# A change to a kernel

A Trainium2 kernel in Tile. Each change is traced through the code before it is run; then its result is given, and at the end why.

## The inputs

From the reference program:

~~~python
D_MODEL = 1024
BATCH = 1
SEQ = 1024
DEPTH = 2
N_MIXERS = 2
N_LRU = (DEPTH + 1) // 2
N_FOX = DEPTH // 2
D_RNN = D_MODEL
LRU_BLOCKS = 16
LRU_BLOCK_DIM = D_RNN // LRU_BLOCKS
CONV_WIDTH = 4
LRU_C = 8.0
N_HEADS = 16
HEAD_DIM = D_MODEL // N_HEADS
Q_BLOCK = 128
D_FF = 4 * D_MODEL
EPS = 1e-6
NEG_INF = -1e30
kernel_name = "hawk_fox_interleaved_trunk"
_drawn_inputs = setup_inputs
def setup_inputs(seed: int = 0) -> dict:
    key = jax.random.key(seed)
    ks = jax.random.split(key, 20)
    f32 = jnp.float32
    nrm = lambda k, shape, fan_in: jax.random.normal(k, shape, f32) * (fan_in ** -0.5)
    a0 = jax.random.uniform(ks[12], (N_LRU, D_RNN), f32, minval=0.9, maxval=0.999)
    return {
        "x": jax.random.normal(ks[0], (BATCH, SEQ, D_MODEL), f32),
        "mix_norm": 1.0 + 0.02 * jax.random.normal(ks[1], (DEPTH, D_MODEL), f32),
        "mlp_norm": 1.0 + 0.02 * jax.random.normal(ks[2], (DEPTH, D_MODEL), f32),
        "mlp_w1": nrm(ks[3], (DEPTH, D_MODEL, D_FF), D_MODEL),
        "mlp_w2": nrm(ks[4], (DEPTH, D_FF, D_MODEL), D_FF),
        "lru_w_in": nrm(ks[5], (N_LRU, D_MODEL, 2 * D_RNN), D_MODEL),
        "lru_conv_w": nrm(ks[6], (N_LRU, CONV_WIDTH, D_RNN), CONV_WIDTH),
        "lru_conv_b": 0.02 * jax.random.normal(ks[7], (N_LRU, D_RNN), f32),
        "lru_w_r": nrm(ks[8], (N_LRU, LRU_BLOCKS, LRU_BLOCK_DIM, LRU_BLOCK_DIM), LRU_BLOCK_DIM),
        "lru_b_r": 0.1 * jax.random.normal(ks[9], (N_LRU, LRU_BLOCKS, LRU_BLOCK_DIM), f32),
        "lru_w_i": nrm(ks[10], (N_LRU, LRU_BLOCKS, LRU_BLOCK_DIM, LRU_BLOCK_DIM), LRU_BLOCK_DIM),
        "lru_b_i": 0.1 * jax.random.normal(ks[11], (N_LRU, LRU_BLOCKS, LRU_BLOCK_DIM), f32),
        "lru_lambda": jnp.log(a0) - jnp.log1p(-a0),
        "lru_w_out": nrm(ks[13], (N_LRU, D_RNN, D_MODEL), D_RNN),
        "fox_w_in": nrm(ks[14], (N_FOX, D_MODEL, 3 * D_MODEL + N_HEADS), D_MODEL),
        "fox_b_f": jax.random.uniform(ks[15], (N_FOX, N_HEADS), f32, minval=1.0, maxval=6.0),
        "fox_q_gain": 1.0 + 0.02 * jax.random.normal(ks[16], (N_FOX, HEAD_DIM), f32),
        "fox_k_gain": 1.0 + 0.02 * jax.random.normal(ks[17], (N_FOX, HEAD_DIM), f32),
        "fox_w_out": nrm(ks[18], (N_FOX, D_MODEL, D_MODEL), D_MODEL),
    }
def setup_inputs(seed=0):
    import zlib
    import numpy as np
    out = dict(_drawn_inputs(seed))
    spreads = {}
    factors = {'mix_norm': 4.195,
     'lru_b_r': 5.683,
     'lru_b_i': 3.745,
     'fox_q_gain': 8.0,
     'fox_k_gain': 8.0,
     'mlp_norm': 3.873}
    for name, (base, spread) in spreads.items():
        noise = np.random.default_rng([zlib.crc32(name.encode()), seed]).standard_normal(out[name].shape)
        drawn = base * np.exp(spread * noise) if base else spread * noise
        out[name] = __import__('jax').numpy.asarray(drawn.astype(out[name].dtype))
    for name, factor in factors.items():
        out[name] = (out[name] * factor).astype(out[name].dtype)
    return out
~~~

## The kernel

This version passes the check below. Parts that the changes do not touch are left out, as marked.

~~~python
from contextlib import ExitStack, contextmanager
import concourse.bass as bass
import concourse.tile as tile
from concourse import mybir
from concourse.masks import make_identity
from concourse._compat import with_exitstack
F32 = mybir.dt.float32
F32R = mybir.dt.float32r
AF = mybir.ActivationFunctionType
ALU = mybir.AluOpType
PSUM = bass.MemoryType.PSUM
DRAM = bass.MemoryType.DRAM
P = 128
# ... lines 14 to 17 left out
def tile_trunk(
    ctx: ExitStack,
# ... lines 20 to 25 left out
    lru_w_in: bass.AP,
    lru_conv_w: bass.AP,
    lru_conv_b: bass.AP,
    lru_w_r: bass.AP,
    lru_b_r: bass.AP,
    lru_w_i: bass.AP,
# ... lines 32 to 40 left out
):
    nc = tc.nc
    S = x.shape[1]
    D = x.shape[2]
    FF = mlp_w1.shape[2]
    NH = fox_b_f.shape[1]
    HD = D // NH
    HPT = P // HD
    KT = D // P
    TT = S // P
    H = S // 2
    HB = H // P
    NCH = FF // D
    HALVES = (slice(0, H), slice(H, S))
    const = ctx.enter_context(tc.tile_pool(name="const", bufs=1))
    dram = ctx.enter_context(tc.tile_pool(name="dram", bufs=1, space=DRAM))
# ... lines 57 to 77 stand in the diff
    ones_h = const.tile([P, P], F32R, name="ones_h")
    pcol = const.tile([P, 2 * P], F32, name="pcol")
    sp8 = const.tile([P, 2, KT], F32, name="sp8")
    eps = const.tile([P, 1], F32, name="eps")
    nc.gpsimd.memset(eps, EPS)
    rho = const.tile([P, S], F32, name="rho")
    unit = const.tile([P, 1], F32, name="unit")
    nc.gpsimd.memset(unit, 1.0)
    x_sp = dram.tile([KT, P, S], F32, name="x_sp")
    o_sp = dram.tile([KT, P, S], F32, name="o_sp")
    c_sp = dram.tile([NH, 6, S], F32, name="c_sp")
    def split_w(raw):
        wh = now["w"].tile([P, KT, P], F32R, tag="wh", name="wh", bufs=2)
        wl = now["w"].tile([P, KT, P], F32R, tag="wl", name="wl", bufs=2)
        nc.scalar.copy(wh, raw)
        nc.gpsimd.tensor_tensor(wl, raw, wh.bitcast(F32), ALU.subtract)
        return wh, wl
    def load_w(w2d, r0, c0):
        raw = now["w"].tile([P, KT, P], F32, tag="raw", name="raw", bufs=2)
        nc.sync.dma_start(
            raw, w2d[r0:r0 + D, c0:c0 + P].rearrange("(k p) n -> p k n", p=P)
        )
        return split_w(raw)
    def project(ps, w, acts, hf):
        wh, wl = w
        sl = HALVES[hf]
        n = len(acts)
        for k, (xh, xl) in enumerate(acts):
            nc.tensor.matmul(ps, wh[:, k, :], xh[:, sl], start=k == 0, stop=False)
            nc.tensor.matmul(ps, wl[:, k, :], xh[:, sl], start=False, stop=False)
            nc.tensor.matmul(ps, wh[:, k, :], xl[:, sl], start=False, stop=k == n - 1)
    def split_to(hi, lo, src):
        nc.scalar.copy(hi, src)
        nc.vector.tensor_tensor(lo, src, hi.bitcast(F32), ALU.subtract)
    def pair_tiles(pool, tag):
        return [
            (
                pool.tile([P, S], F32R, tag=f"{tag}h{k}", name=f"{tag}h{k}"),
                pool.tile([P, S], F32R, tag=f"{tag}l{k}", name=f"{tag}l{k}"),
            )
            for k in range(KT)
# ... lines 119 to 125 left out
    def sumsq_add(ssq, src, first, hf, tmp):
        acc = ssq[:, HALVES[hf]]
        if first:
            nc.scalar.activation(acc, src, AF.Square)
        else:
            sq = tmp("sq")
            nc.scalar.activation(sq, src, AF.Square)
            nc.gpsimd.tensor_tensor(acc, acc, sq, ALU.add)
    def rsqrt(dst, v, bias, tmp, table):
        t = tmp("rs")
        with tc.issue_after(table):
            nc.scalar.activation(t, v, AF.Ln, bias=bias)
            nc.scalar.activation(dst, t, AF.Exp, scale=-0.5)
        t = tmp("rs")
        nc.scalar.activation(t, dst, AF.Square)
        nc.vector.scalar_tensor_tensor(t, v, bias, t, ALU.add, ALU.mult)
        nc.vector.tensor_scalar(t, t, -0.5, 1.5, ALU.mult, ALU.add)
        nc.vector.tensor_tensor(dst, dst, t, ALU.mult)
# ... lines 144 to 147 left out
    def mean_bcast(sq, ones, tmp, tag="mn"):
        sh = tmp("sh", F32R)
        sl = tmp("sl", F32R)
        split_to(sh, sl, sq)
        ps = bank(tag)
        nc.tensor.matmul(ps, ones, sh, start=True, stop=False)
        nc.tensor.matmul(ps, ones, sl, start=False, stop=True)
        return ps
    def norm_rho(ssq, hf, tmp, tag="mn"):
        sl = HALVES[hf]
        ps = mean_bcast(ssq[:, sl], ones_d, tmp, tag)
        rsqrt(rho[:, sl], ps, eps, tmp, ln_exp_table().ins)
    def temps(pool, share={}, **bufs):
        def tmp(name, dt=F32):
            tag = share.get(name, name)
            return pool.tile([P, H], dt, tag=tag, name=f"t_{name}", bufs=bufs.get(tag, 1))
        return tmp
    cols = {}
# ... lines 166 to 172 stand in the diff
        tmp = temps(st, sq=2)
        xt = []
        def load_x(hf):
            for t in range(hf * HB, (hf + 1) * HB):
                xt.append(st.tile([P, D], F32, name=f"xt{t}"))
                nc.sync.dma_start(xt[t], x[0, t * P:(t + 1) * P, :])
        prows = []
        for i in range(2):
            prows.append(st.tile([P, P], F32, name=f"prow{i}"))
            nc.vector.memset(prows[i], 0.0)
        n_rows = [0, 0]
        def rows(i, name, *aps):
            cols[name] = i * P + n_rows[i]
            c0 = 0
            for ap in aps:
                n, w = ap.shape
# ... lines 189 to 191 left out
        def to_columns(i):
            ps = bank("mn")
            nc.tensor.transpose(ps[:, :P], prows[i], ident)
            nc.vector.tensor_copy(pcol[:, i * P:(i + 1) * P], ps[:, :P])
        def col(name, k=0):
            c = cols[name] + k
            return pcol[:, c:c + 1]
        rows(0, "mix", mix_norm.rearrange("l (k p) -> (l k) p", p=P))
        load_x(0)
        to_columns(0)
        first_w = [load_w(lru_w_in[0], 0, c0) for c0 in (D, 0)]
        load_x(1)
        rows(1, "mlp", mlp_norm.rearrange("l (k p) -> (l k) p", p=P))
        rows(1, "cw", lru_conv_w[0].rearrange("j (k p) -> (j k) p", p=P))
        rows(1, "cb", lru_conv_b[0].rearrange("(k p) -> k p", p=P))
        rows(1, "br", lru_b_r[0].rearrange("(k j) d -> k (j d)", j=HPT))
        rows(1, "bi", lru_b_i[0].rearrange("(k j) d -> k (j d)", j=HPT))
# ... lines 209 to 211 left out
        cst = st.tile([P, 2, P], F32, name="cst")
        nc.vector.memset(cst[:, 0, :], 1.0 / D)
# ... lines 214 to 219 left out
        def lru_rates():
# ... lines 221 to 224 left out
            s4 = st.tile([P, KT], F32, name="s4")
            nc.vector.scalar_tensor_tensor(s1, lam, -1.0, lam, ALU.mult, ALU.min)
            nc.scalar.activation(s1, s1, AF.Sigmoid)
            nc.vector.tensor_scalar(s2, s1, -1.0, 2.0, ALU.mult, ALU.add)
            nc.vector.reciprocal(s2, s2)
            nc.vector.tensor_tensor(s2, s2, s1, ALU.mult)
            nc.vector.tensor_tensor(s3, s2, s2, ALU.mult)
            n_terms = 10
            nc.vector.memset(s4, 2.0 / (2 * n_terms - 1))
            for j in range(n_terms - 2, -1, -1):
                nc.vector.tensor_tensor(s4, s4, s3, ALU.mult)
                nc.vector.tensor_scalar(s4, s4, 1.0, 2.0 / (2 * j + 1), ALU.mult, ALU.add)
            nc.vector.tensor_tensor(s4, s4, s2, ALU.mult)
            nc.vector.tensor_scalar(s1, lam, -1.0, 0.0, ALU.mult, ALU.max)
            nc.vector.tensor_tensor(s4, s4, s1, ALU.add)
            nc.vector.tensor_scalar(sp8[:, 0, :], s4, 8.0, None, ALU.mult)
            nc.vector.tensor_scalar(sp8[:, 1, :], s4, -8.0, None, ALU.mult)
        ssq = st.tile([P, S], F32, name="ssq")
        for hf in range(2):
            sl = HALVES[hf]
            xk = []
            for k in range(KT):
                ps = bank(("tp", "sc", "pv", "tp", "sc")[k % 5])
# ... lines 248 to 252 left out
                gain_split(acts[k], ps, col("mix", k), sl)
                xk.append(st.tile([P, H], F32, tag="xk", name="xk", bufs=2 * KT))
                nc.vector.tensor_copy(xk[k], ps)
                sumsq_add(ssq, xk[k], k == 0, hf, tmp)
                nc.sync.dma_start(x_sp[k][:, sl], xk[k])
            norm_rho(ssq, hf, tmp)
            if hf == 0:
                to_columns(1)
                lru_rates()
        for v, r0 in ((1.0, 0), (-1.0, 4)):
            rows_v = st.tile([NH, 2, S], F32, tag="pm", name="pm", bufs=2)
            nc.gpsimd.memset(rows_v, v)
            nc.scalar.dma_start(c_sp[:, r0:r0 + 2], rows_v)
# ... lines 266 to 276 stand in the diff
            nc.vector.tensor_tensor(t, a, b, ALU.subtract)
            return t
        yield "p1", x11
        yield "p2", x21
        t1 = made(x12, x11)
        yield "p5", t1
        t2 = made(x22, t1)
        yield "p6", t2
# ... lines 285 to 301 stand in the diff
            if p == "p6":
                a21, a22, a11 = raw(21, u), raw(22, u), raw(11, u)
                s1 = total("s1", a21, a22, ALU.add)
                s2 = total("s2", s1, a11, ALU.subtract)
                kept[u] = s1, s2, total("s3", a11, a21, ALU.subtract)
                return s2
            if p in ("p5", "p7"):
                return kept[u][0 if p == "p5" else 2]
            if p == "p3":
                a12 = raw(12, u)
                nc.vector.tensor_tensor(a12, a12, kept[u][1], ALU.subtract)
                return a12
            return raw({"p1": 11, "p2": 12, "p4": 22}[p], u)
# ... lines 315 to 321 stand in the diff
                banks[p] = new_banks(("p1", "p2", "p5").index(p))
            else:
                banks[p] = banks["p5" if p == "p3" else "p1"]
# ... lines 325 to 333 stand in the diff
                    for q in range(nd):
                        c = (ii * nd + q) * P
                        wh, wl = w[:, 0, c:c + P], w[:, 1, c:c + P]
                        ps = banks[p][q]
                        go = dict(skip_group_check=not fresh)
                        nc.tensor.matmul(ps, wh, x[:, 0], start=fresh and i == 0, stop=False, **go)
                        nc.tensor.matmul(ps, wl, x[:, 0], start=False, stop=False, **go)
# ... lines 341 to 390 stand in the diff
                    nh, kh = blk // 10 - 1, blk % 10 - 1
                    r, c = (kh * NP + 2 * u) * P, (4 * g + 2 * nh) * P
                    return w1[r:r + 2 * P, c:c + 2 * P].rearrange("(i p) n -> p i n", p=P)
                def store(p, q, t):
                    nc.sync.dma_start(hid[2 * g + q][PRODUCTS.index(p)], t)
                def hidden(key, q, c, hf):
                    t = hp.tile([P, H], F32, tag="h", name="h", bufs=8)
                    nc.vector.scalar_tensor_tensor(
                        t, c, 0.0, rho[:, HALVES[hf]], ALU.max, ALU.mult
# ... lines 400 to 402 left out
                def evict(p, q, ps):
                    if p in ("p1", "p6", "p5"):
                        held[p, q] = t = hp.tile([P, H], F32, tag="cp", name="cp", bufs=6)
# ... lines 406 to 408 left out
                        hidden(21, q, ps, 0)
                    else:
                        t = held[{"p2": "p1", "p7": "p5", "p3": "p6"}[p], q]
                        nc.vector.tensor_tensor(t, ps, t, ALU.add)
                        hidden({"p2": 11, "p7": 22, "p3": 12}[p], q, t, p != "p2")
                    if p == "p4":
# ... lines 415 to 429 stand in the diff
                    nh, kh = blk // 10 - 1, blk % 10 - 1
                    j = NP * ch + u
# ... lines 432 to 441 stand in the diff
                        "p4": ((1, 0, True),),
                    }[p]:
                        d = q + n * NP
                        xd = xs[d][:, HALVES[hf]]
# ... lines 446 to 453 stand in the diff
            def tmp(name, dt=F32):
                return lp.tile([P, S], dt, tag=name, name=f"l_{name}", bufs=1 + (name == "g"))
            graws = []
# ... lines 457 to 508 stand in the diff
                a2 = tmp("a2")
                nc.scalar.activation(a2, rg, AF.Square)
                nc.vector.scalar_tensor_tensor(th, a2, 1.0, th, ALU.add, ALU.mult)
                nc.scalar.activation(th, th, AF.Sqrt)
                nc.gpsimd.tensor_tensor(ig, ig, xc, ALU.mult)
                nc.vector.tensor_tensor(ig, ig, th, ALU.mult)
                hs = tmp("hs")
# ... lines 516 to 522 stand in the diff
    def operands():
        now["a"] = a_st.enter_context(scope("a1", "right"))
        acts2.extend(pair_tiles(now["a"], "a"))
    def fin0(p, d, hf, xd, tmp):
        sl = HALVES[hf]
        gain_split(acts2[d], xd, col("mix", KT + d), sl)
# ... lines 529 to 541 stand in the diff
        mask = fp.tile([P, H], F32, name="mask")
        nc.gpsimd.memset(mask, 0.0)
        nc.gpsimd.affine_select(
            out=mask[:, H - P:], in_=mask[:, H - P:], compare_op=ALU.is_ge, fill=NEG,
            base=0, pattern=[[-1, P]], channel_multiplier=1,
        )
        gqk = fp.tile([P, 1], F32, name="gqk")
        nc.vector.tensor_copy(gqk, col("qkg"))
        nc.vector.tensor_scalar(gqk[:HD], gqk[:HD], HD ** -0.5, None, ALU.mult)
        table = ln_exp_table().ins
        def head_norm(ps, gain, hf):
            n = tmp("hn")
            nc.vector.tensor_tensor(n, ps, rho[:, HALVES[hf]], ALU.mult)
# ... lines 555 to 558 left out
            rsqrt(f, pm, eps, tmp, table)
            nc.vector.scalar_tensor_tensor(n, n, gain, f, ALU.mult, ALU.mult)
            return n
        def query_key(h):
            raw = now["w"].tile([P, KT, P], F32, tag="raw", name="raw", bufs=2)
            for j in range(2):
                c0 = j * D + h * HD
                nc.sync.dma_start(
                    raw[:, :, j * HD:(j + 1) * HD],
                    fox_w_in[0][:, c0:c0 + HD].rearrange("(k p) n -> p k n", p=P),
                )
            w = split_w(raw)
            q1, q2, k1, k2 = (
                fp.tile([np_, S], F32R, tag=n, name=n, bufs=3)
                for n, np_ in (("q1", P), ("q2", HD + 4), ("k1", P), ("k2", HD + 4))
            )
            def half(hf):
                sl = HALVES[hf]
                ps = bank("pj")
                project(ps, w, acts2, hf)
                n = head_norm(ps, gqk, hf)
                nc.scalar.copy(q1[:HD, sl], n[:HD])
                nc.vector.tensor_tensor(
                    q2[:HD, sl], n[:HD], q1[:HD, sl].bitcast(F32), ALU.subtract
                )
                nc.scalar.copy(k1[HD:, sl], n[HD:])
                nc.vector.tensor_tensor(
                    k1[:HD, sl], n[HD:], k1[HD:, sl].bitcast(F32), ALU.subtract
                )
                nc.sync.dma_start(q1[HD:, sl].bitcast(F32), q1[:HD, sl].bitcast(F32))
                nc.sync.dma_start(k2[:HD, sl].bitcast(F32), k1[HD:, sl].bitcast(F32))
            return (q1, q2, k1, k2), half
        def values(p):
            w = load_w(fox_w_in[0], 0, 2 * D + p * P)
            V = [fp.tile([P, TT, 2, HD], F32R, tag="v", name="v", bufs=4) for j in range(HPT)]
            def half(hf):
# ... lines 595 to 604 left out
                src = pt.rearrange("p (b j d) -> p b j d", b=HB, j=HPT)
# ... lines 606 to 609 left out
        def softmax_rows(head, i):
# ... lines 611 to 616 left out
            for c0, c1 in zip(cuts, cuts[1:]):
# ... lines 618 to 620 left out
                ks = slice(c0, c0 + nn)
# ... lines 622 to 657 left out
        def weigh_values(po, V, pt, b2, first, last):
            for n, bo in enumerate((1, 0)):
                vb = V[:, 2 * b2 + bo].rearrange("p a d -> p (a d)")
                for m, src in enumerate(pt):
                    nc.tensor.matmul(
                        po[:, :2 * P], vb, src[:, n].rearrange("p u q -> p (u q)"),
                        start=first and n == 0 and m == 0, stop=last and n == 1 and m == 1,
                    )
        def put_out(h, g, po):
            lo = fp.tile([HD, 2 * P], F32, tag="lo", name="lo", bufs=2)
            nc.scalar.copy(lo, po[HD:, :2 * P])
            o = fp.tile([HD, 2 * P], F32, tag="o", name="o", bufs=2)
            nc.vector.tensor_tensor(o, po[:HD, :2 * P], lo, ALU.add)
            nc.sync.dma_start(
                o_sp[h // HPT, (h % HPT) * HD:(h % HPT + 1) * HD, g * 2 * P:(g + 1) * 2 * P], o
            )
        os_ = pair_tiles(now["a"], "a")
        def load_out(p):
            for sl in HALVES:
                o = tmp("hn")
                nc.sync.dma_start(o, o_sp[p][:, sl])
                split_to(os_[p][0][:, sl], os_[p][1][:, sl], o)
        heads, vals = {}, {}
        halves = {}
        def decay_rows(h):
            _, q2, _, k2 = heads[h]
            nc.sync.dma_start(q2[HD:, :].bitcast(F32), c_sp[h, 2:6])
            nc.sync.dma_start(k2[HD:, :].bitcast(F32), c_sp[h, 0:4])
        def decay():
            raw = now["w"].tile([P, KT, P], F32, tag="raw", name="raw", bufs=2)
            nc.vector.memset(raw, 0.0)
            nc.sync.dma_start(
                raw[:, :, :NH], fox_w_in[0][:, 3 * D:].rearrange("(k p) n -> p k n", p=P)
            )
            Q = 32
            w = now["w"].tile([P, KT, P], F32R, tag="wh", name="wf", bufs=2)
            nc.scalar.copy(w, raw)
            nc.gpsimd.tensor_tensor(
                w[:, :, Q:Q + NH], raw[:, :, :NH], w[:, :, :NH].bitcast(F32), ALU.subtract
            )
# ... lines 698 to 704 stand in the diff
                    for m in range(2):
                        nc.tensor.matmul(
                            ps, w[:, k, :], a2[m][:, sl],
                            start=k == 0 and m == 0, stop=k == KT - 1 and m == 1,
                        )
                nc.scalar.copy(z[:, sl], ps[Q:Q + NH])
                nc.vector.tensor_tensor(z[:, sl], ps[:NH], z[:, sl], ALU.add)
            nc.vector.tensor_tensor(z, z, rho[:NH], ALU.mult)
            nc.vector.tensor_scalar(z, z, 1.0, col("bf")[:NH], ALU.mult, ALU.add)
            lf = row("lf")[:NH]
            nc.vector.scalar_tensor_tensor(lf, z, -1.0, z, ALU.mult, ALU.min)
            sig = nc.scalar.activation(lf, lf, AF.Sigmoid)
            with tc.issue_after(sig.ins):
                nc.scalar.activation(lf, lf, AF.Ln, scale=-1.0, bias=1.0)
            t = ln_exp_table().ins
            nc.vector.scalar_tensor_tensor(z, z, 0.0, lf, ALU.min, ALU.add)
            nc.vector.tensor_tensor_scan(
                lf, unit[:NH].to_broadcast([NH, S]), z, 0.0, ALU.mult, ALU.add
            )
            chi, clo = row("chi", F32R)[:NH], row("clo", F32R)[:NH]
            split_to(chi, clo, lf)
            nc.sync.dma_start(c_sp[:, 2], chi.bitcast(F32))
            nc.sync.dma_start(c_sp[:, 3], clo.bitcast(F32))
            return t
        def prepare(h, step):
            if h >= NH:
                return
            if step == 0:
                heads[h], halves["qk"] = query_key(h)
                if h > 1:
                    decay_rows(h)
            if step < 2:
                halves["qk"](step)
            else:
                p, hf = divmod(h + 1, HPT)
                if p < NH // HPT:
                    if hf == 0:
                        vals[p], halves["v"] = values(p)
                    halves["v"](hf)
        groups = [(h, g) for h in range(NH) for g in range(TT // 2)]
        rows_of = {}
        def scores(i):
            if i < len(groups):
                h, g = groups[i]
                rows_of[i] = [softmax_rows(heads[h], 2 * g + u) for u in range(2)]
        waiting = None
        def finish(w):
            if w is not None:
                h, g, b2, po, pt = w
# ... lines 754 to 765 stand in the diff
        scores(0)
        for i, (h, g) in enumerate(groups):
            for step in range(3):
                if g == PREP_AT[step] and (h > 0 or step == 2):
                    prepare(h + 1, step)
            if h == NH - 1 and g == 1:
                for p in range(KT - 1):
                    load_out(p)
            scores(i + 1)
            Es = rows_of.pop(i)
            po = bank("pv")
            for b2 in range(g + 1):
                pt = transpose_rows(Es, b2, b2 == g)
                finish(waiting)
# ... lines 780 to 785 stand in the diff
        late.append((d, hf, xd))
        if p not in ("p3", "p4"):
# ... lines 788 to 794 stand in the diff
            nc.scalar.copy(y, ps)
            nc.sync.dma_start(
                out[0, HALVES[hf], d * P:(d + 1) * P].rearrange("(b p) n -> p b n", p=P),
                y.rearrange("p (b n) -> p b n", b=HB),
            )
    mlp(1, units, fin1, lambda: None, lambda tmp: None)
_INS = [
    "x", "mix_norm", "mlp_norm", "mlp_w1", "mlp_w2", "lru_w_in", "lru_conv_w", "lru_conv_b",
    "lru_w_r", "lru_b_r", "lru_w_i", "lru_b_i", "lru_lambda", "lru_w_out", "fox_w_in",
    "fox_b_f", "fox_q_gain", "fox_k_gain", "fox_w_out",
]
def kernel(**inputs):
# ... lines 807 to 813 left out
    for name in _INS:
        a = _np.ascontiguousarray(inputs[name])
        arrays[f"in_{name}_dram"] = a
        args.append(
            nc.dram_tensor(
                f"in_{name}_dram", a.shape, _mybir.dt.from_np(a.dtype), kind="ExternalInput"
            ).ap()
        )
    shape = tuple(inputs["x"].shape)
    args.append(nc.dram_tensor("out_0_dram", shape, F32, kind="ExternalOutput").ap())
# ... lines 824 to 827 left out
~~~

## The check

Each version is built for the chip and then run in the instruction-level simulator with its race detector on. The run must end, and the outputs must be finite and agree with the reference within bounds. A version can fail by a data race, a semaphore race, a deadlock, NaN or inf, wrong values, a read of memory that it has not written, or a refusal by the build. The simulator fills memory that was never written with NaN and refuses most reads of bytes that still belong to an earlier tile. Tile gives a tile its slot at its first write; tiles of one tag take their slots in the order in which the code first writes them, while other ready work may be reordered; a deadlock over slots is found when the kernel is built. The race detector takes semaphore waits and drains, with what follows from them, as order. Queue order serves between TensorE's matmuls and transposes, except in the row-tile case below; on another engine it does not order a compute instruction's write after an earlier compute instruction's read, whatever the distance. It also counts as data races, when nothing orders them, two engines on one PSUM bank and 32-partition quadrant, reads included; two matmuls from different row tiles of one tiling mode into one bank and quadrant; and two Pool instructions in which different Q7 cores both read or both write the same 16 partitions, the cores being counted from each operand's start partition. A wait on an engine's compute instruction covers its earlier compute instructions. Most reads of SBUF or PSUM bytes last written under another tensor's name are refused, padding included.

## Change 1, to the kernel above

~~~diff
--- before.py
+++ after.py
@@ -57,21 +57,19 @@
     def scope(name, side=None):
         return tc.tile_pool(name=name, bufs=1, side=side, reuse_waits="tile")
     now = {}
+    psum = ctx.enter_context(tc.tile_pool(name="psum", bufs=1, space=PSUM))
+    BANKS = {"pj": (0, 1), "sc": (2, 3), "tp": (4, 5), "mn": (6,), "pv": (7,),
+             "out": (0, 1, 2, 3, 6, 7, 4, 5)}
+    taken = {}
+    def bank(tag):
+        if isinstance(tag, str):
+            n = taken[tag] = taken.get(tag, -1) + 1
+            tag = BANKS[tag][n % len(BANKS[tag])]
+        return psum.tile([P, H], F32, tag=f"b{tag}", name=f"ps_b{tag}", bufs=1)
     @contextmanager
-    def stage(name, **banks):
-        with ExitStack() as st:
-            pool = tc.tile_pool(name=f"ps_{name}", bufs=1, space=PSUM, reuse_waits="tile")
-            saved = dict(now)
-            now.update(psum=st.enter_context(pool), banks=banks)
-            now.update(w=st.enter_context(scope(f"w_{name}")))
+    def weights(name):
+        with scope(f"w_{name}") as now["w"]:
             yield
-        now.clear()
-        now.update(saved)
-    PLAIN = {"pj": 2, "sc": 2, "tp": 2, "mn": 1, "pv": 1}
-    def bank(tag):
-        return now["psum"].tile(
-            [P, H], F32, tag=tag, name=f"ps_{tag}", bufs=now["banks"].get(tag, 1)
-        )
     ident = const.tile([P, P], F32, name="ident")
     make_identity(nc, ident)
     ones_d = const.tile([P, P], F32R, name="ones_d")
@@ -166,7 +164,7 @@
     nc.scalar.preload_act_table_set("natural_log_exp_and_others")
     ops_st = ctx.enter_context(ExitStack())
     first_st = ctx.enter_context(ExitStack())
-    first_st.enter_context(stage("first", **PLAIN))
+    first_st.enter_context(weights("first"))
     apool = first_st.enter_context(scope("a0"))
     acts = pair_tiles(apool, "a")
     with scope("start") as st:
@@ -266,11 +264,20 @@
     PRODUCTS = ("p1", "p2", "p6", "p5", "p7", "p3", "p4")
     NP = KT // 2
     turn, sets = [0], [0]
-    def split_unit(pool, tag, bufs, src, sub=None):
-        hl = pool.tile([P, 2, H], F32R, tag=tag, name=tag, bufs=bufs)
+    def split_unit(pool, tag, bufs, src, sub=None, hl=None):
+        if hl is None:
+            hl = pool.tile([P, 2, H], F32R, tag=tag, name=tag, bufs=bufs)
         nc.scalar.copy(hl[:, 0], src)
         (sub or nc.vector).tensor_tensor(hl[:, 1], src, hl[:, 0].bitcast(F32), ALU.subtract)
         return hl
+    def raw_unit(src):
+        t = now["w"].tile([P, H], F32, tag="raw", name="wraw", bufs=6)
+        nc.sync.dma_start(t.rearrange("p (i n) -> p i n", n=src.shape[2]), src)
+        return t
+    def weight_unit(src):
+        turn[0] += 1
+        eng = nc.gpsimd if turn[0] % 7 in (0, 2, 4, 6) else nc.vector
+        return split_unit(now["w"], "whl", 5, src, eng)
     def operand_sums(tile, x11, x12, x21, x22):
         def made(a, b):
             t = tile()
@@ -285,17 +292,14 @@
         yield "p7", made(x22, x12)
         yield "p3", x22
         yield "p4", made(x21, t2)
-    def strassen(nd, load, right, evict, n_raw, n_hl, n_s):
-        wp = now["w"]
+    def strassen(nd, load, right, evict, sp, n_s, behind=None):
         ni = 4 // nd
         nu = NP // ni
         kept = {}
         def raw(blk, u):
-            t = wp.tile([P, H], F32, tag="raw", name="wraw", bufs=n_raw)
-            nc.sync.dma_start(t.rearrange("p (i n) -> p i n", i=ni), load(blk, u))
-            return t
+            return raw_unit(load(blk, u))
         def total(tag, a, b, op):
-            t = wp.tile([P, H], F32, tag=tag, name=tag, bufs=n_s)
+            t = sp.tile([P, H], F32, tag=tag, name=tag, bufs=n_s)
             nc.vector.tensor_tensor(t, a, b, op)
             return t
         def left(p, u):
@@ -315,7 +319,7 @@
         def new_banks(n):
             n_sets = 8 // nd
             s = (sets[0] + min(n, n_sets - 1)) % n_sets
-            return [bank(f"g{s * nd + q}") for q in range(nd)]
+            return [bank(s * nd + q) for q in range(nd)]
         banks = {}
         for p in PRODUCTS:
             if p in ("p1", "p2", "p5"):
@@ -325,9 +329,7 @@
             fresh = p in ("p1", "p2", "p5")
             for u in range(nu):
                 src = left(p, u)
-                turn[0] += 1
-                eng = nc.gpsimd if turn[0] % 7 in (0, 2, 4, 6) else nc.vector
-                w = split_unit(wp, "whl", n_hl, src, eng)
+                w = weight_unit(src)
                 for ii in range(ni):
                     i = u * ni + ii
                     x = right(p, i)
@@ -341,50 +343,84 @@
                         nc.tensor.matmul(ps, wh, x[:, 1], start=False, stop=i == NP - 1, **go)
             for q in range(nd):
                 evict(p, q, banks[p][q])
+            if p == "p1" and behind:
+                behind()
         sets[0] += min(3, 8 // nd - 1)
     def mixer_out(name, w2d, ys, g0, close):
         tu = ops_st.enter_context(scope(f"tu_{name}"))
-        units = {p: [None] * NP for p in PRODUCTS}
+        units = {
+            p: [
+                tu.tile([P, 2, H], F32R, name=f"u{p}{i}") if i < NP - 1 or p == "p1" else None
+                for i in range(NP)
+            ]
+            for p in PRODUCTS
+        }
         ssq = rho
-        def prepare(pool, tp, i, xs):
-            b = {}
-            for (a, hf), xd in xs.items():
-                b[a, hf] = tp.tile([P, H], F32, tag="b", name="b", bufs=4)
-                nc.scalar.activation(
-                    b[a, hf], xd, AF.Identity, scale=col("mlp", g0 + i + a * NP)
-                )
-            new = lambda: tp.tile([P, H], F32, tag="t", name="t", bufs=3)
-            for p, src in operand_sums(new, b[0, 0], b[0, 1], b[1, 0], b[1, 1]):
-                units[p][i] = split_unit(pool, f"u{p}{i}", 1, src)
-        with scope(f"tp_{name}", "right") as tp:
-            tmp = temps(tp, {"sh": "b", "sl": "b", "rs": "t"}, b=4, t=3)
-            with stage(name, **PLAIN):
-                for i in range(NP):
-                    xs = {}
-                    for a in range(2):
-                        d = i + a * NP
-                        w = load_w(w2d, 0, d * P)
-                        for hf in range(2):
-                            sl = HALVES[hf]
-                            xd = tp.tile([P, H], F32, tag="x", name="x", bufs=4)
-                            nc.sync.dma_start(xd, x_sp[d][:, sl])
-                            ps = bank(("pj", "sc")[hf])
-                            project(ps, w, ys, hf)
-                            nc.vector.tensor_tensor(xd, ps, xd, ALU.add)
-                            nc.sync.dma_start(x_sp[d][:, sl], xd)
-                            sumsq_add(ssq, xd, d == 0, hf, tmp)
-                            xs[a, hf] = xd
-                    if i < NP - 1:
-                        prepare(tu, tp, i, xs)
+        order = [i + a * NP for i in range(NP) for a in range(2)]
+        ND = 3
+        with scope(f"tp_{name}") as tp:
+            tmp = temps(tp)
+            xs, begun, last = {}, {}, None
+            def prepare(i):
+                for (a, hf), xd in xs.items():
+                    nc.scalar.activation(
+                        xd, xd, AF.Identity, scale=col("mlp", g0 + i + a * NP)
+                    )
+                new = lambda: tp.tile([P, H], F32, tag="t", name="t", bufs=3)
+                for p, src in operand_sums(new, xs[0, 0], xs[0, 1], xs[1, 0], xs[1, 1]):
+                    if units[p][i] is None:
+                        units[p][i] = last.tile([P, 2, H], F32R, name=f"u{p}{i}")
+                    split_unit(None, None, None, src, hl=units[p][i])
+            def begin(d):
+                ws = []
+                for u in range(2):
+                    r = u * NP * P
+                    ws.append(weight_unit(raw_unit(
+                        w2d[r:r + NP * P, d * P:(d + 1) * P].rearrange("(k p) n -> p k n", p=P)
+                    )))
+                ps = [bank("out") for hf in range(2)]
+                begun[d] = ws, ps
                 for hf in range(2):
-                    norm_rho(ssq, hf, tmp)
-            prepare(ops_st.enter_context(scope(f"tv_{name}")), tp, NP - 1, xs)
-        close()
+                    out_part(d, hf, range(KT - 1))
+            def out_part(d, hf, ks):
+                ws, ps = begun[d]
+                for k in ks:
+                    w, c = ws[k // NP], k % NP * P
+                    wh, wl = w[:, 0, c:c + P], w[:, 1, c:c + P]
+                    yh, yl = (y[:, HALVES[hf]] for y in ys[k])
+                    nc.tensor.matmul(ps[hf], wh, yh, start=k == 0, stop=False)
+                    nc.tensor.matmul(ps[hf], wl, yh, start=False, stop=False)
+                    nc.tensor.matmul(ps[hf], wh, yl, start=False, stop=k == KT - 1)
+            for d in order[:ND]:
+                begin(d)
+            for n, d in enumerate(order):
+                if n >= ND:
+                    begin(d)
+                a, i = divmod(d, NP)
+                for hf in range(2):
+                    sl = HALVES[hf]
+                    xd = tp.tile([P, H], F32, tag="x", name="x", bufs=4)
+                    nc.sync.dma_start(xd, x_sp[d][:, sl])
+                    out_part(d, hf, [KT - 1])
+                    nc.vector.tensor_tensor(xd, begun[d][1][hf], xd, ALU.add)
+                    nc.sync.dma_start(x_sp[d][:, sl], xd)
+                    sumsq_add(ssq, xd, d == 0, hf, tmp)
+                    xs[a, hf] = xd
+                if n % 2:
+                    if i == NP - 1:
+                        close()
+                        last = ops_st.enter_context(scope(f"tv_{name}", "right"))
+                    prepare(i)
         return units
     hid = [dram.tile([7, P, H], F32, name=f"hid{j}") for j in range(FF // (2 * P))]
     def mlp(layer, units, final, between, after):
         w1, w2 = mlp_w1[layer], mlp_w2[layer]
-        with stage(f"m1{layer}"), scope(f"h{layer}") as hp:
+        with scope(f"s{layer}") as sp, scope(f"h{layer}") as hp:
+            sets[0] = 1
+            def norm():
+                for hf in range(2):
+                    norm_rho(rho, hf, lambda n, dt=F32: hp.tile(
+                        [P, H], dt, tag="t", name=f"t_{n}", bufs=6), hf)
             for g in range(FF // (4 * P)):
                 held, h = {}, {}
                 def load(blk, u):
@@ -415,15 +451,15 @@
                         new = lambda: hp.tile([P, H], F32, tag="t", name="t", bufs=6)
                         for o, src in operand_sums(new, *(h[k, q] for k in (11, 12, 21, 22))):
                             store(o, q, src)
-                strassen(2, load, lambda p, i: units[p][i], evict, 6, 5, 2)
+                strassen(2, load, lambda p, i: units[p][i], evict, sp, 2, None if g else norm)
         ops_st.close()
         between()
-        with stage(f"m2{layer}"), scope(f"x{layer}") as xp:
-            xs = []
-            for d in range(KT):
-                xd = xp.tile([P, S], F32, name=f"x{d}")
-                nc.sync.dma_start(xd, x_sp[d])
-                xs.append(xd)
+        with scope(f"t{layer}") as tp, scope(f"x{layer}") as xp, scope(f"q{layer}") as sp2:
+            xs = [xp.tile([P, S], F32, name=f"x{d}") for d in range(KT)]
+            sets[0] = 0
+            def load_x(n, hf):
+                for d in range(n * NP, (n + 1) * NP):
+                    nc.sync.dma_start(xs[d][:, HALVES[hf]], x_sp[d][:, HALVES[hf]])
             tmp = temps(xp, {"sh": "sq", "sl": "sq", "rs": "sq"}, sq=3)
             for ch in range(NCH):
                 def load(blk, u):
@@ -432,10 +468,12 @@
                     r = (4 * (j // 2) + 2 * kh + j % 2) * P
                     return w2[r:r + P, nh * H:(nh + 1) * H].rearrange("(i p) n -> p i n", p=P)
                 def right(p, i):
-                    t = now["w"].tile([P, H], F32, tag="traw", name="traw", bufs=6)
+                    t = tp.tile([P, H], F32, tag="traw", name="traw", bufs=6)
                     nc.sync.dma_start(t, hid[NP * ch + i][PRODUCTS.index(p)])
-                    return split_unit(now["w"], "thl", 6, t)
+                    return split_unit(tp, "thl", 6, t)
                 def evict(p, q, ps):
+                    if ch == q == 0 and p in ("p1", "p2", "p6", "p7"):
+                        load_x(*{"p1": (0, 0), "p2": (0, 1), "p6": (1, 1), "p7": (1, 0)}[p])
                     for n, hf, done in {
                         "p1": ((0, 0, False),), "p2": ((0, 0, True),), "p6": ((0, 1, False),),
                         "p5": ((1, 1, False),), "p7": ((1, 1, True),), "p3": ((0, 1, True),),
@@ -446,8 +484,9 @@
                         nc.vector.tensor_tensor(xd, ps, xd, ALU.add)
                         if done and ch == NCH - 1:
                             final(p, d, hf, xd, tmp)
-                strassen(4, load, right, evict, 7, 6, 4)
-            after(tmp)
+                    if p == "p3" and q == 3 and ch == NCH - 1:
+                        after(tmp)
+                strassen(4, load, right, evict, sp2, 4)
     with ExitStack() as ys_st:
         ys = pair_tiles(ys_st.enter_context(scope("ys", "right")), "b")
         with scope("lru") as lp:
@@ -457,52 +496,15 @@
             for i in range(2):
                 graws.append(lp.tile([P, 2, P], F32, name=f"graw{i}"))
                 nc.gpsimd.memset(graws[i], 0.0)
-            for c in range(KT):
-                wx = load_w(lru_w_in[0], 0, D + c * P) if c else first_w[0]
-                graw = graws[c % 2]
-                for gi, gw in enumerate((lru_w_r, lru_w_i)):
-                    for j in range(HPT):
-                        js = slice(j * HD, (j + 1) * HD)
-                        nc.sync.dma_start(graw[js, gi, js], gw[0, c * HPT + j])
-                wg = load_w(lru_w_in[0], 0, c * P) if c else first_w[1]
-                gh = lp.tile([P, 2, P], F32R, tag="gh", name="gh", bufs=2)
-                gl = lp.tile([P, 2, P], F32R, tag="gl", name="gl", bufs=1)
-                split_to(gh, gl, graw)
-                xp = lp.tile([P, 3 + S], F32, tag="xp", name="xp", bufs=1)
-                nc.gpsimd.memset(xp[:, 0:3], 0.0)
-                for hf in range(2):
-                    ps = bank("pj")
-                    project(ps, wx, acts, hf)
-                    nc.vector.tensor_tensor(
-                        xp[:, 3 + hf * H:3 + (hf + 1) * H], ps, rho[:, HALVES[hf]], ALU.mult
-                    )
-                g = tmp("g")
-                for hf in range(2):
-                    ps = bank("sc")
-                    project(ps, wg, acts, hf)
-                    nc.vector.tensor_tensor(g[:, HALVES[hf]], ps, rho[:, HALVES[hf]], ALU.mult)
-                nc.scalar.activation(g, g, AF.Gelu_apprx_tanh)
-                xc = tmp("xc")
-                nc.vector.tensor_scalar(
-                    xc, xp[:, 0:S], col("cw", c), col("cb", c), ALU.mult, ALU.add
-                )
-                for j in range(1, 4):
-                    nc.vector.scalar_tensor_tensor(
-                        xc, xp[:, j:j + S], col("cw", j * KT + c), xc, ALU.mult, ALU.add
-                    )
-                xch, xcl = tmp("xch", F32R), tmp("xcl", F32R)
-                split_to(xch, xcl, xc)
-                gates = []
-                for gi, bias in enumerate(("br", "bi")):
-                    gt = tmp(bias)
+            def gates(c, xc, xch, xcl, g, gh, gl):
+                rg, ig = (tmp(bias) for bias in ("br", "bi"))
+                for gi, (gt, bias) in enumerate(((rg, "br"), (ig, "bi"))):
                     for sl in HALVES:
                         ps = bank("tp")
                         nc.tensor.matmul(ps, gh[:, gi, :], xch[:, sl], start=True, stop=False)
                         nc.tensor.matmul(ps, gl[:, gi, :], xch[:, sl], start=False, stop=False)
                         nc.tensor.matmul(ps, gh[:, gi, :], xcl[:, sl], start=False, stop=True)
                         nc.scalar.activation(gt[:, sl], ps, AF.Sigmoid, bias=col(bias, c))
-                    gates.append(gt)
-                rg, ig = gates
                 th = tmp("th")
                 nc.scalar.activation(th, rg, AF.Tanh, scale=sp8[:, 0, c:c + 1])
                 nc.scalar.activation(rg, rg, AF.Exp, scale=sp8[:, 1, c:c + 1])
@@ -516,7 +518,49 @@
                 nc.vector.tensor_tensor_scan(hs, rg, ig, 0.0, ALU.mult, ALU.add)
                 nc.vector.tensor_tensor(g, g, hs, ALU.mult)
                 split_to(ys[c][0], ys[c][1], g)
+            conv = None
+            for c in range(KT):
+                wx = load_w(lru_w_in[0], 0, D + c * P) if c else first_w[0]
+                graw = graws[c % 2]
+                for gi, gw in enumerate((lru_w_r, lru_w_i)):
+                    for j in range(HPT):
+                        js = slice(j * HD, (j + 1) * HD)
+                        nc.sync.dma_start(graw[js, gi, js], gw[0, c * HPT + j])
+                wg = load_w(lru_w_in[0], 0, c * P) if c else first_w[1]
+                xp = lp.tile([P, 3 + S], F32, tag="xp", name="xp", bufs=1)
+                nc.gpsimd.memset(xp[:, 0:3], 0.0)
+                for hf in range(2):
+                    ps = bank("pj")
+                    project(ps, wx, acts, hf)
+                    nc.vector.tensor_tensor(
+                        xp[:, 3 + hf * H:3 + (hf + 1) * H], ps, rho[:, HALVES[hf]], ALU.mult
+                    )
+                if conv:
+                    gates(*conv)
+                gh = lp.tile([P, 2, P], F32R, tag="gh", name="gh", bufs=2)
+                gl = lp.tile([P, 2, P], F32R, tag="gl", name="gl", bufs=1)
+                split_to(gh, gl, graw)
+                xc = tmp("xc")
+                nc.vector.tensor_scalar(
+                    xc, xp[:, 0:S], col("cw", c), col("cb", c), ALU.mult, ALU.add
+                )
+                for j in range(1, 4):
+                    nc.vector.scalar_tensor_tensor(
+                        xc, xp[:, j:j + S], col("cw", j * KT + c), xc, ALU.mult, ALU.add
+                    )
+                xch, xcl = tmp("xch", F32R), tmp("xcl", F32R)
+                split_to(xch, xcl, xc)
+                g = tmp("g")
+                for hf in range(2):
+                    ps = bank("sc")
+                    project(ps, wg, acts, hf)
+                    nc.vector.tensor_tensor(g[:, HALVES[hf]], ps, rho[:, HALVES[hf]], ALU.mult)
+                nc.scalar.activation(g, g, AF.Gelu_apprx_tanh)
+                conv = c, xc, xch, xcl, g, gh, gl
+            gates(*conv)
         first_st.close()
+        mw_st = ctx.enter_context(ExitStack())
+        mw_st.enter_context(weights("m0"))
         units = mixer_out("b0", lru_w_out[0], ys, 0, ys_st.close)
     a_st = ctx.enter_context(ExitStack())
     acts2, begun = [], set()
@@ -529,13 +573,11 @@
         sumsq_add(rho, xd, hf not in begun, hf, tmp)
         begun.add(hf)
         nc.sync.dma_start(x_sp[d][:, sl], xd)
-    def rho0(tmp):
-        for hf in range(2):
-            norm_rho(rho, hf, tmp, f"g{(sets[0] + 1) % 2 * 4 + hf}")
-    mlp(0, units, fin0, operands, rho0)
+    mlp(0, units, fin0, operands, lambda tmp: norm_rho(rho, 1, tmp, 2))
+    mw_st.close()
     PT_BUFS = 3
     PREP_AT = (0, 1, 3)
-    with stage("fox", **PLAIN), scope("fox") as fp:
+    with weights("fox"), scope("fox") as fp:
         tmp = temps(fp, {"rs": "sh", "hf": "sl"}, hn=2, sq=2, sh=2)
         zero = fp.tile([P, 1], F32, name="zero")
         nc.gpsimd.memset(zero, 0.0)
@@ -698,7 +740,9 @@
             def row(name, dt=F32):
                 return fp.tile([P, S], dt, tag="E", name=name, bufs=4)
             z = row("z")[:NH]
-            for hf in range(2):
+            for hf in (1, 0):
+                if hf == 0:
+                    norm_rho(rho, 0, tmp)
                 sl = HALVES[hf]
                 ps = bank("pj")
                 for k, a2 in enumerate(acts2):
@@ -754,12 +798,13 @@
                 weigh_values(po, vals[h // HPT][h % HPT], pt, b2, b2 == 0, b2 == g)
                 if b2 == g:
                     put_out(h, g, po)
-        for hf in range(2):
-            prepare(0, hf)
+        heads[0], first_qk = query_key(0)
+        first_qk(1)
+        table = decay()
+        first_qk(0)
         vals[0], first_v = values(0)
         for hf in range(2):
             first_v(hf)
-        table = decay()
         for hf in range(2):
             prepare(1, hf)
             decay_rows(hf)
@@ -780,6 +825,7 @@
                 waiting = (h, g, b2, po, pt)
         finish(waiting)
         load_out(KT - 1)
+    mw_st.enter_context(weights("m1"))
     units = mixer_out("b1", fox_w_out[0], os_, KT, a_st.close)
     late = []
     def fin1(p, d, hf, xd, tmp):
@@ -788,7 +834,7 @@
             return
         while late:
             d, hf, xd = late.pop(0)
-            ps = bank(f"g{(sets[0] + 1) % 2 * 4 + d % 4}")
+            ps = bank(d % 4)
             for b in range(HB):
                 nc.tensor.transpose(ps[:, b * P:(b + 1) * P], xd[:, b * P:(b + 1) * P], ident)
             y = tmp("sq")
~~~

### Trace

1. The hunks, in order.
 - `stage` with per-stage PSUM pools becomes one pool `psum`, tags `b0`..`b7`, `bufs=1`, with `bank` rotating over `BANKS`; `weights` sets `now["w"]` only.
 - First stage: `weights("first")`.
 - `split_unit` gains `hl`; `raw_unit` (6 × 2 KiB) and `weight_unit` (`whl`, 5 × 4 KiB) are new.
 - `strassen` takes `sp`, `n_s`, `behind`; its banks become integers.
 - `mixer_out` is rewritten: `begin`/`out_part`, `ND = 3`, scaling in place, units in `tu`/`tv`.
 - `mlp`: norm behind p1; `x` loads by halves; pools `s`, `t`, `q`; `after` at p3.
 - LRU: `gates` runs one column late.
 - Fox: half 1 first, half 0 normalised inside `decay`. `fin1` uses `bank(d % 4)`.

2. PSUM pool. Eight tags of `[P, H]` F32, 2 KiB each, fill eight banks exactly. `pj` 0,1; `sc` 2,3; `tp` 4,5; `mn` 6; `pv` 7 keep the old counts 2,2,2,1,1. Strict alternation can differ from "any free slot" if one bank is held across two later calls. The visible calls (`project` then evict, gates) release in order. The `softmax_rows` and transpose bodies are left out, so their holding pattern cannot be read; two tiles used alternately would behave as before.

3. Does `now["w"]` ever name a closed pool? w_first serves through the LRU loop. Then m0 opens after `first_st.close()`, `mw_st.close()` precedes `weights("fox")`, and m1 is entered after the fox block. Each use follows an entry. Left side: w_m0, tu, tp (closed), s0, h0 (closed), tu closed by `ops_st.close()`, then t0, x0, q0, then w_m0. Right side: ys closed by `close()`, tv, tv closed, a1. Both are last in, first out.

4. `mixer_out`, weights. `begin` for three columns makes six `whl` tiles against five slots. Does the sixth wait for ever? `ws[0]` of the first column serves k 0..3, all inside `begin`'s `range(KT - 1)`. Only `ws[1]` waits for k = 7. At the sixth tile, `ws[0]` of column 0 is free once its matmuls end, and they precede it. At n = 3 two more are needed; `ws[1]` of column 0 ended at n = 0, and `ws[0]` of columns 4 and 1 are also done. No cycle.

5. `mixer_out`, banks. "out" is 0,1,2,3,6,7,4,5. The three begun columns take 0,1 / 2,3 / 6,7; n = 3 takes 4,5; n = 4 takes 0,1, read at n = 0. n = 7 takes 4,5, read at n = 3. Sixteen calls return the counter to a multiple of 8, so b1 starts at bank 0 too. Each accumulation has one `start` (k = 0) and ends at k = 7. Can another open group clear its bits? The Trainium skill's PSUM page says first_mm clears the 2 KiB bank in the quadrants written; every open group owns a whole bank, so no.

6. Shapes. w2d piece: `[P, 4, 128]`, n = 128, i = 4, 512 in all. `c = k % NP * P` selects block k of unit `k // NP`. w1 piece `[P, 2, 256]`; w2 piece `[P, 1, 512]`. All fill `raw`.

7. `xd` is read by the `x_sp` store and `sumsq_add`, then overwritten by Identity with `scale`. Is that write ordered after the DMA's read? They are accesses to one tile with known regions, so the write-after-read edge is generated with a semaphore. `x` has 4 slots, exactly four live per pair; the next pair's first load waits for `prepare`'s readers, all earlier in code. `t` has 3: t1, t2, p7's, then p4's in t1's slot. The first `sumsq_add` is order[0] = 0, where `d == 0` overwrites `rho`.

8. Units. For i < 3 and for p1 at 3 the tile is in `tu` (22 tiles); the other six come from `last`, opened before `prepare(3)` after `close()`. All `out_part` calls of n = 7 precede `close()`, so `ys` has no later reader.

9. Space at the mixer, in bytes. const: 3 × 512 + 1024 + 64 + 32 + 4096 + 32 = 6784. tu 90112. w 12288 + 20480 = 32768. tp: x 8192, t 6144, sq 2048 = 16384. Right: 16 × 4096 = 65536. Sum 211584 against about 208 KiB: about 1,200 left. The b1 case has the same right side, since `os_` shares the tags of `acts2`. MLP first part: 6784 + 32768 + 90112 + 24576 + 12288 + 40960 = 207488. Second part: 6784 + 32768 + 36864 + 32768 + 6144 + 24576 + 65536 = 205440. All fit on the printed tiles, the first one narrowly.

10. Norm behind p1. `sets[0] = 1`, nd = 2: p1 banks 2,3; p2 4,5; p5 6,7. The norm uses 0,1, free. Group 1 has sets 4, so p1 takes 0,1 after the norm's readers. Does an eviction read `rho` too early? p1's goes to `held`; `hidden` is first used by p2, after `behind()`. Lines 406 to 408 are partly unseen, but `hidden(21, q, ps, 0)` closes them and block 21 is p6's. The norm takes eight `t` tiles over six slots, each freed by earlier code.

11. Second part. `xs` tiles get a slot at their first half load. p1 loads (0,0) and uses it; p2 loads (0,1), used by p6; p6 loads (1,1), used by p5; p7 loads (1,0), used by p4. Every half has a load before its first read.
 Banks at ch = 3: sets 3, p1 on 4..7, p5 on 0..3, p3 on 0..3.

12. `after` runs at p3, q = 3. Half 1 is finished by p7 (n = 1) and p3 (n = 0), so all eight squares are in `rho` half 1. `bank(2)` waits for the p3, q = 2 eviction, earlier in code. p4 is on 4..7. Half 0 remains a sum until fox.

13. `fin1` at p3, q = 0 drains `late` into banks 0..3 while p3's q = 1..3 still hold theirs. Is that a cycle? The transpose into `b1` waits for the add of q = 1, which is on VectorE, needs only its own matmuls and `x` tile, and does not depend on the transpose. It may be placed first. The old expression with sets 55 gave (56 % 2) × 4 = 0, the same four banks, so the structure is also unchanged.

14. LRU pipelining. In trip c, the `wx` project fills `xp`, then `gates(c - 1)` reads the old xc, xch, xcl, gh and gl, and only then are the single-buffered new ones written. `g` has two slots. `graw` is split before trip c + 2 reloads it. `gates(*conv)` after the loop does column 7 inside `lru`. No tag is needed while held by a later reader.

15. Fox. `first_qk(1)` reads `rho` half 1, already normalised. `decay` takes z half 1, calls `norm_rho(rho, 0, tmp)`, takes z half 0, and multiplies by all of `rho` afterwards. `first_qk(0)` follows. Query weights hold one `wh` slot while `decay` takes the other; `values(0)` then reuses `decay`'s. `decay_rows(0)` and `(1)` come after `heads[1]` exists. `sh` (2) and `sl` serve the norm in order; `E` has four rows for z, lf, chi, clo. No value is read before its norm.

16. Weighing. No certain fault was found. The remaining risks are the margin of about 1,200 bytes of step 9 and the unseen holding patterns of step 2. The riskiest new access is the half-normalised `rho`: it is closed by `if hf == 0: norm_rho(rho, 0, tmp)` standing before `first_qk(0)` and the z product. The forecast is a pass.

Verdict before the run: it passes the check (chance of passing: 83 in 100).

### Result

The version passed the check. It also gave the right result on a Trainium2 chip.

## Why change 1 passed

A near version deadlocked:

~~~text
DeadlockException: Deadlock detected!
Tile wf_8315 (needed by I-8316, InstTensorCopy from kernel.py::736) is waiting for a slot of tag 'wh' of pool 'w_fox' (bufs=2); all of that tag's slots are held by wh_8208, wh_8218.
Tile raw_8793 (needed by I-8794, InstDMACopy from kernel.py::95) is waiting for a slot of tag 'raw' (without tag= or offset=, a tile's tag is its name) of pool 'w_fox' (bufs=2); all of that tag's slots are held by raw_8312, raw_8476.
If the tiles on a line above must be live at the same time, raise bufs= for their tag or give some of them another tag.
  line 870, in kernel: with _tile.TileContext(nc) as tc:
~~~

From that version to this one:

~~~diff
--- before.py
+++ after.py
@@ -800,10 +800,10 @@
                     put_out(h, g, po)
         heads[0], first_qk = query_key(0)
-        vals[0], first_v = values(0)
         first_qk(1)
-        first_v(1)
         table = decay()
         first_qk(0)
-        first_v(0)
+        vals[0], first_v = values(0)
+        for hf in range(2):
+            first_v(hf)
         for hf in range(2):
             prepare(1, hf)
~~~

The easiest place to break is tag `wh` of pool `w_fox`, which has `bufs=2`. With half 1 taken first, `query_key(0)` writes a `wh` tile whose last readers are the matmuls of `first_qk(0)`. These come after `table = decay()`, because `decay` normalises half 0 of `rho` through `norm_rho(rho, 0, tmp)`. `decay` needs a `wh` slot itself, for `w`, named `wf`. So during `decay` only one other `wh` tile may be unfinished. `vals[0], first_v = values(0)` standing below `first_qk(0)` keeps that true: one slot for the query weights, one for `wf`.

The near version called `values(0)` before `decay()` and `first_v(0)` after it. Both slots were then held across `decay`, and the message says so: `wf_8315` waits while `wh_8208` and `wh_8218` hold the tag. These are the query and value weights, the only `wh` tiles that the code writes in `w_fox` before `decay`. Their last readers lie behind `wf` in code order. For the query weights, the matmuls of `first_qk(0)` also write a `pj` bank whose tag `decay`'s own matmuls, which read `wf`, have to write first. The `raw` line is likely a consequence: `raw_8312` is likely `decay`'s own `raw`, kept by the copy into `wf`.

The rule comes from the check and the message: a tag's tiles are first written in code order, and a slot returns only after its holder's last reader.

The trace in hindsight. Step 15 decided it: "Query weights hold one `wh` slot while `decay` takes the other". That is the count the near version broke. Step 16 named the half-normalised `rho` as the riskiest access, and `norm_rho(rho, 0, tmp)` standing before `first_qk(0)` closes that. One statement is false: step 10 gives block 21 to p6. The `else` branch of `evict` has no entry for p4, so `hidden(21, q, ps, 0)` has to be p4's branch, as p4 is also the product for `(1, 0, True)` in the second part. The step's conclusion, that an eviction first reads `rho` at p2, stands. The recount agrees: 211584 bytes leave about 1,200 of about 208 KiB, and the MLP sums are 207488 and 205440. Step 2 rested on left-out bodies of `softmax_rows` and the transpose, and step 10 partly on left-out eviction lines. The pass settles both doubts for this version, and also the narrow space margin and the `fin1` bank question of step 13. The right result on the chip is a separate run.

To carry over. When a change splits a weight tile's uses around another routine that takes a slot of the same tag, count the tiles of that tag whose last reader stands after the routine, and add the routine's own tile before comparing with `bufs`.
